# A change to a kernel

A Trainium2 kernel in Tile for eight cores. Each change is traced through the code before it is run; then its result is given, and at the end why.

## The inputs

From the reference program:

~~~python
D_MODEL = 1024
BATCH = 1
SEQ = 1024
DEPTH = 1
N_HEADS_A = 16
N_KV_A = 2
HEAD_DIM_A = 64
GROUP_A = N_HEADS_A // N_KV_A
CMP_BLOCK = 32
CMP_STRIDE = 16
CMP_HIDDEN = 128
SEL_BLOCK = 64
SEL_TOPK = 16
WINDOW = 512
Q_BLOCK = 128
N_HEADS_R = 4
KEY_DIM_R = 128
VAL_DIM_R = 256
RET_CHUNK = 128
D_FF = ((8 * D_MODEL + 767) // 768) * 256
ROPE_THETA = 10000.0
EPS = 1e-6
NEG = -1e30
BIG = 1e9
W_Q_A = N_HEADS_A * HEAD_DIM_A
W_KV_A = 3 * 2 * N_KV_A * HEAD_DIM_A
W_G_A = 3 * N_HEADS_A
W_Q_R = N_HEADS_R * KEY_DIM_R
W_K_R = N_HEADS_R * KEY_DIM_R
W_V_R = N_HEADS_R * VAL_DIM_R
W_G_R = N_HEADS_R * VAL_DIM_R
W_MERGE = 2 * D_MODEL
IN_WIDTHS = (W_Q_A, W_KV_A, W_G_A, W_Q_R, W_K_R, W_V_R, W_G_R, W_MERGE)
IN_SPLITS = tuple(int(v) for v in np.cumsum(IN_WIDTHS)[:-1])
N_IN = sum(IN_WIDTHS)
kernel_name = "nsa_retention_gated_hybrid_block"
_drawn_inputs = setup_float32
def setup_float32(seed: int = 0) -> dict:
    key = jax.random.key(0)
    ks = jax.random.split(key, 20)
    f32 = jnp.float32
    L = DEPTH
    nrm = lambda k, shape, s: jax.random.normal(k, shape, f32) * s
    gain = lambda k: 1.0 + 0.1 * jax.random.normal(k, (L, D_MODEL), f32)
    cmp_in = CMP_BLOCK * HEAD_DIM_A
    return {
        "x": jax.random.normal(ks[0], (BATCH, SEQ, D_MODEL), f32),
        "g_pre_mix": gain(ks[1]),
        "w_in": nrm(ks[2], (L, D_MODEL, N_IN), D_MODEL ** -0.5),
        "cmp_pos_k": nrm(ks[3], (L, CMP_BLOCK, HEAD_DIM_A), 0.1),
        "cmp_w1_k": nrm(ks[4], (L, cmp_in, CMP_HIDDEN), cmp_in ** -0.5),
        "cmp_w2_k": nrm(ks[5], (L, CMP_HIDDEN, HEAD_DIM_A), CMP_HIDDEN ** -0.5),
        "cmp_pos_v": nrm(ks[6], (L, CMP_BLOCK, HEAD_DIM_A), 0.1),
        "cmp_w1_v": nrm(ks[7], (L, cmp_in, CMP_HIDDEN), cmp_in ** -0.5),
        "cmp_w2_v": nrm(ks[8], (L, CMP_HIDDEN, HEAD_DIM_A), CMP_HIDDEN ** -0.5),
        "w_branch_a": nrm(ks[9], (L, N_HEADS_A * HEAD_DIM_A, D_MODEL), (N_HEADS_A * HEAD_DIM_A) ** -0.5),
        "w_branch_b": nrm(ks[10], (L, N_HEADS_R * VAL_DIM_R, D_MODEL), (N_HEADS_R * VAL_DIM_R) ** -0.5),
        "w_out": nrm(ks[11], (L, D_MODEL, D_MODEL), D_MODEL ** -0.5),
        "g_post_mix": gain(ks[12]),
        "g_pre_ffn": gain(ks[13]),
        "w_ffn_gate": nrm(ks[14], (L, D_MODEL, D_FF), D_MODEL ** -0.5),
        "w_ffn_up": nrm(ks[15], (L, D_MODEL, D_FF), D_MODEL ** -0.5),
        "w_ffn_down": nrm(ks[16], (L, D_FF, D_MODEL), D_FF ** -0.5),
        "g_post_ffn": gain(ks[17]),
    }
def setup_float32(seed=0):
    import zlib
    import numpy as np
    out = dict(_drawn_inputs(seed))
    spreads = {}
    factors = {'cmp_pos_k': 8.0}
    for name, (base, spread) in spreads.items():
        noise = np.random.default_rng([zlib.crc32(name.encode()), seed]).standard_normal(out[name].shape)
        drawn = base * np.exp(spread * noise) if base else spread * noise
        out[name] = __import__('jax').numpy.asarray(drawn.astype(out[name].dtype))
    for name, factor in factors.items():
        out[name] = (out[name] * factor).astype(out[name].dtype)
    return out
def setup_inputs():
    return {k: jnp.asarray(v).astype(jnp.bfloat16) for k, v in setup_float32(0).items()}
~~~

## The kernel

This version passes the check below. Parts that the changes do not touch are left out, as marked.

~~~python
from contextlib import ExitStack
import numpy as np
import ml_dtypes
import concourse.bass as bass
import concourse.tile as tile
from concourse.kernels.custom_comms.operand import DstId, remote_transfer
from concourse.libnrt import PhysicalAddress, get_dma_mask_from_physical, logical_to_physical_core_id
from concourse import mybir
BF = mybir.dt.bfloat16
F32 = mybir.dt.float32
ACT = mybir.ActivationFunctionType
ALU = mybir.AluOpType
AX = mybir.AxisListType
GROUPS = [list(range(8))]
NPBF = ml_dtypes.bfloat16
S = 1024
D = 1024
P = 128
KT = 8
NT = 8
# ... lines 21 to 34 left out
def _tables():
    pos = np.arange(S, dtype=np.float64)
# ... lines 37 to 67 left out
    t = np.arange(S)
    valid = (n[None, :] * 16 + 31 <= t[:, None]) & (n[None, :] < 63)
    mc = np.where(valid, 0.0, NEG)
    mcq = mc.reshape(NT, P, 64).transpose(1, 0, 2)
    mcq = np.concatenate([mcq, np.broadcast_to(m_edge_q[:, None], (P, NT, P))], 2).reshape(P, NT * 192)
    mck = np.full((P, NT, P), NEG)
    mck[:64] = mc.T.reshape(64, NT, P)
    mck = mck.reshape(P, NT * P)
# ... lines 76 to 89 left out
def kernel(tc, ins, outs):
# ... lines 91 to 97 left out
    w_in = ins["w_in"][0].rearrange("(k p) c -> p k c", p=P)
    pid = nc.sync.partition_id()
    grp = nc.sync.snap(pid // 4)
    tg = nc.sync.snap(pid % 4)
    half = nc.sync.snap(pid % 2)
    with ExitStack() as es:
        ENG = mybir.EngineType
        es.enter_context(tc.manual_schedule(engines={ENG.PE, ENG.DVE, ENG.Activation, ENG.Pool}))
# ... lines 106 to 115 stand in the diff
        at = aes.enter_context(tc.sbuf_pool(name="at", bufs=1))
        tmp = aes.enter_context(tc.sbuf_pool(name="atmp", bufs=2))
        fr = fes.enter_context(tc.sbuf_pool(name="fr", bufs=1))
        ftm = fes.enter_context(tc.sbuf_pool(name="ftm", bufs=2))
        tc.swap_default_side()
        nhalf = con.tile([P, 1], F32, name="nhalf")
        nc.gpsimd.memset(nhalf[:], -0.5)
        x2 = []
        for t in range(2):
            xt = fr.tile([P, D], BF, name="x2_%d" % t)
            nc.sync.dma_start(out=xt[:], in_=x[bass.ds(tg * 256 + t * P, P), :])
            x2.append(xt)
# ... lines 128 to 153 left out
        def load(out, in_):
# ... lines 155 to 157 left out
            stream.append(d)
        def wload(pool, src):
            t = pool.tile([P, 8, 1024], BF, name="wch")
            for k in range(src.shape[1]):
                load(t[:, k, 0:src.shape[2]], src[:, k, :])
# ... lines 163 to 172 left out
        load_qk(256, O_KR + grp * 256)
        mcm = at.tile([P, NT * 192 + NT * P], BF, name="mcm")
        load(mcm[:], d_mc[:, :])
        mcq = mcm[:, 0:NT * 192]
        mck = mcm[:, NT * 192:]
        for k in (0, 2, 4, 6):
            load(c1[:, k:k + 2, 512:1024], w_in[:, k:k + 2, bass.ds(O_VR + grp * 512, 512)])
        xown = con.tile([P, D], BF, name="xown")
# ... lines 181 to 191 stand in the diff
        warm_up(7)
        ks_a = at.tile([67, S], BF, name="ks_a")
        kw_a = at.tile([67, S], BF, name="kw_a")
        kcm_a = at.tile([67, P], BF, name="kcm_a")
        kcmh = at.tile([P, 64], BF, name="kcmh")
        vc_n = at.tile([P, 65], BF, name="vc_n")
        kvs = fr.tile([P, 772], BF, name="kvs")
        for b, t in ((0, kcm_a), (1, ks_a), (2, kw_a)):
# ... lines 200 to 205 left out
        nc.gpsimd.memset(vc_n[:], 0.0)
        nc.gpsimd.memset(vc_n[0:64, 64:65], 1.0)
        h2 = fr.tile([P, KT, 256], BF, name="h2")
# ... lines 209 to 211 left out
        kvr = at.tile([P, 4, 772], BF, name="kvr")
        qT = at.tile([P, S], BF, name="qT")
# ... lines 214 to 216 left out
        cc = ces.enter_context(tc.collective(replica_groups=GROUPS, shared_outs=[kvr[:], qT[:], rrv[:], vrv[:]], sems=4))
        passed = cc.remote_sem_update_broadcast(cc.sems[3]).ins
        def to_group(n, pieces, outs_):
            for arm in tc.SwitchCoreId([ENG.Pool]):
# ... lines 221 to 223 left out
                for m in range(4):
# ... lines 225 to 229 left out
                    for q, (dst, src) in enumerate(ps):
                        mask = sum(1 << e for e in range(4 * m + q * w, 4 * m + (q + 1) * w))
                        assert mask & free == mask
                        sends.append(remote_transfer(dst_ids=[DstId(rid=pa.rid, pnc=pa.pnc)], dma_engine_mask=mask, remote_sem=cc.sems[n].sem, src=src, dst=dst))
                cc.remote_dma_fused(sends)
            cc.wait_inc(cc.sems[n], 16, acquire=outs_)
        def rms_r(src, junk):
            ss = sm.tile([P, 1], F32, name="ss")
            nc.scalar.activation(out=junk, in_=src, func=ACT.Square, accum_out=ss[:])
            r = sm.tile([P, 1], F32, name="r")
            nc.vector.tensor_scalar(out=r[:], in0=ss[:], scalar1=1.0 / D, scalar2=EPS, op0=ALU.mult, op1=ALU.add)
            r2 = sm.tile([P, 1], F32, name="r2")
# ... lines 242 to 248 stand in the diff
        rr = [rms_r(x2[t][:], h2[:, 4 * t:4 * t + 4, :].rearrange("p a b -> p (a b)")) for t in range(2)]
        for t in range(2):
            nc.vector.tensor_scalar_mul(out=x2[t][:], in0=x2[t][:], scalar1=rr[t][:])
        for t in range(2):
            norm_t(x2[t], h2[:, :, t * P:(t + 1) * P], gpre[:, 0:8])
            if t == 0:
                warm_up(2)
        def pair(w, col, scale):
            pz = ps2.tile([P, 2, 256], F32, name="pz", tag="sp")
            for u in range(2):
                for k in range(KT):
                    nc.tensor.matmul(pz[:, u, :], w[:, k, col + u * P:col + (u + 1) * P], h2[:, k, :], start=(k == 0), stop=(k == KT - 1))
            zb = ftm.tile([P, 2, 256], BF, name="zb")
# ... lines 262 to 268 stand in the diff
            t2 = ftm.tile([P, 2, 256], BF, name="t2")
            nc.vector.tensor_mul(t2[:], pr[:], cs[:, 2 * tbl + 1, :].unsqueeze(1).to_broadcast([P, 2, 256]))
            return t1, t2
        def q_out(j, zb):
            t1, t2 = rope(zb, 0, r64)
            nc.vector.tensor_add(qsnd[:, 2 * j:2 * j + 2, :], t1[:], t2[:])
# ... lines 275 to 296 stand in the diff
        nc.vector.tensor_add(kvs[:, 256:512], t1[:, 1, :], t2[:, 1, :])
        to_group(0, lambda m, s_: [(kvr[:, s_, :], kvs[:])], [kvr[:]])
        zq0 = pair(c0, 256, 0.125)
        zq1 = pair(c0, 512, 0.125)
        q_out(0, zq0)
# ... lines 302 to 312 stand in the diff
                nc.tensor.matmul(pbz[a][:], cw1[lo:lo + 64, l, :], posT[lo:lo + 64, l:l + 1], start=(l == 0), stop=(l == 31))
        hb = at.tile([P, 2], F32, name="hb")
        for a in range(2):
            nc.vector.tensor_copy(hb[:, a:a + 1], pbz[a][:])
        def v4(t):
            return t.rearrange("p (a b) -> p a b", a=4)
        kcT = at.tile([P, 64, 16], BF, name="kcT")
        ksh = at.tile([P, S], BF, name="ksh")
        kwh = at.tile([P, S], BF, name="kwh")
        qa = at.tile([67, 2, S], BF, name="qa")
# ... lines 323 to 329 stand in the diff
                src = kcT[lo:lo + 64, 0:63, l] if l < 16 else kcT[lo:lo + 64, 1:64, l - 16]
                nc.tensor.matmul(ph[a][:], cw1[lo:lo + 64, l, :], src, start=(l == 0), stop=(l == 31))
        zr1 = pair(c1, 256, 1.0)
        hx = at.tile([P, 2, 63], F32, name="hx")
        for a in range(2):
            nc.vector.tensor_scalar_add(out=hx[:, a, :], in0=ph[a][:], scalar1=hb[:, a:a + 1])
        hq = at.tile([P, 2, 63], F32, name="hq")
        nc.vector.tensor_mul(hq[:], hx[:], hx[:])
        nc.vector.tensor_scalar(out=hq[:], in0=hq[:], scalar1=0.044715, scalar2=1.0, op0=ALU.mult, op1=ALU.add)
        nc.vector.tensor_mul(hq[:], hq[:], hx[:])
        hth = at.tile([P, 2, 63], F32, name="hth")
        nc.scalar.activation(out=hth[:], in_=hq[:], func=ACT.Tanh, scale=float(np.sqrt(2.0 / np.pi)))
# ... lines 342 to 350 stand in the diff
        nc.vector.tensor_scalar_mul(out=kcmh[64:128, 0:63], in0=pk[:], scalar1=0.5)
        nc.vector.tensor_scalar_mul(out=vc_n[0:63, 0:64], in0=pk2[:], scalar1=0.5)
        for h in range(2):
            nc.vector.tensor_copy(qa[0:64, h, :], qT[64 * h:64 * h + 64, :])
        hTo = con.tile([P, KT, P], BF, name="hTo")
        rsend = con.tile([P, NT, P], BF, name="rsend")
        ysend = con.tile([P, NT, P], BF, name="ysend")
# ... lines 358 to 364 stand in the diff
        own = []
        def own_stats():
            own.append(rms_r(xown[:], x2[0][:]))
# ... lines 368 to 374 stand in the diff
            return ins[name][0].rearrange("(k p) c -> p k c", p=P)
        ret_t = {}
# ... lines 377 to 384 stand in the diff
            inn = tmp.tile([P, P], BF, name="inn")
            nc.vector.tensor_mul(inn[:], pi, rt[:, 0:P])
            qs = kn = None
            if i > 0:
                qs = tmp.tile([P, P], BF, name="qs")
                nc.gpsimd.tensor_tensor(out=qs[:], in0=qr_i, in1=rt[:, P:2 * P], op=ALU.mult)
# ... lines 391 to 407 stand in the diff
                    nc.vector.scalar_tensor_tensor(out=R[:], in0=R[:], scalar=rt[:, 2 * P + 1:2 * P + 2], in1=pu, op0=ALU.mult, op1=ALU.add)
                nc.scalar.copy(out=Rb[:], in_=R[:])
        nms = []
        for b in range(2):
            nm = at.tile([P, 2, 67], BF, name="nm%d" % b)
            nc.gpsimd.memset(nm[:], 0.0)
            nms.append(nm)
        def j_first(i):
            return max(0, i - 4)
        def max_pass(i):
            qsl = slice(i * P, (i + 1) * P)
            W = (i + 1) * P
            j0 = j_first(i)
            nm = nms[i % 2]
            pmx = tmp.tile([P, 2, 4], F32, name="pmx")
            segs = []
            for u, c in enumerate(range(0, W, 512)):
                n = min(512, W - c)
                o = nm[:, :, 65:66] if W <= 512 else pmx[:, :, u:u + 1]
                segs.append([(ks_a, ksh, c, n, mdq if c + n == W else None, n - P, o)])
            cmp_seg = (kcm_a, kcmh, 0, 64, mcq[:, i * 192:i * 192 + (192 if i > j0 + 3 else 64)], 0, nm[:, :, 64:65])
            if i - j0 == 4:
                segs.append([(kw_a, kwh, (j0 + 1) * P, 512, mdq, 384, pmx[:, :, 2:3])])
                segs.append([cmp_seg, (kw_a, kwh, j0 * P, P, True, 0, pmx[:, :, 3:4])])
            else:
                segs.append([(kw_a, kwh, 0, W, mdq, W - P, nm[:, :, 66:67])])
                segs.append([cmp_seg])
            def step(seg):
                ps = ps2.tile([P, 2, 512], F32, name="smx", tag="sp")
                b = 0
                for ka, kh, c, n, mk, mo, o in seg:
                    if mk is not None and mk is not True:
                        mw = mk.shape[1]
                        for h in range(2):
                            nc.tensor.matmul(ps[:, h, b + mo:b + mo + mw], ident, mk, start=True, stop=False, skip_group_check=True)
                    nc.tensor.matmul(ps[:, 0, b:b + n], qT[0:64, qsl], ka[0:64, c:c + n], start=(mk is None), stop=True, skip_group_check=True)
                    nc.tensor.matmul(ps[:, 1, b:b + n], qT[64:128, qsl], kh[64:128, c:c + n], start=(mk is None), stop=True, skip_group_check=True)
                    b += n
                b = 0
# ... lines 447 to 471 stand in the diff
                for u, (ka, j, mk) in enumerate(gr_):
                    nc.tensor.matmul(st[:, u], ka[:, j * P:(j + 1) * P], qa[:, :, qsl], start=True, stop=(mk != 3))
                    if mk == 3:
                        nc.tensor.matmul(st[:, u], ident, mck[:, qsl].unsqueeze(1).to_broadcast([P, 2, P]), start=False, stop=True)
                nc.scalar.activation(out=pt_all[:, g0:g0 + len(gr_)], in_=st[:, 0:len(gr_)], func=ACT.Exp)
                for u, (ka, j, mk) in enumerate(gr_):
                    v = pt_all[:, g0 + u]
                    if mk == 1:
                        nc.gpsimd.affine_select(out=v, in_=v, compare_op=ALU.is_ge, fill=0.0, base=0, pattern=[[0, 2], [1, P]], channel_multiplier=-1)
                    elif mk == 2:
# ... lines 482 to 497 stand in the diff
            po = pos.pop(i)
            sm6 = sm.tile([P, 3, 2], F32, name="sm6")
            nc.vector.tensor_scalar_max(out=sm6[:], in0=po[:, :, :, 64], scalar1=1e-30)
            rc6 = sm.tile([P, 3, 2], F32, name="rc6")
            nc.vector.reciprocal(rc6[:], sm6[:])
            sc6 = sm.tile([P, 3, 2], F32, name="sc6")
            nc.vector.tensor_mul(sc6[:], rc6[:], vrv[:, i // 2, (i % 2) * 134 + 128:(i % 2) * 134 + 134].rearrange("p (h b) -> p b h", b=3))
            yv = tmp.tile([P, 6, 64], BF, name="yv")
            nc.vector.tensor_tensor(out=yv[:], in0=po[:].rearrange("p b h d -> p (b h) d")[:, :, 0:64],
                                    in1=sc6[:].rearrange("p b h -> p (b h)").unsqueeze(2).to_broadcast([P, 6, 64]), op=ALU.mult)
            yvs[i] = yv
# ... lines 509 to 515 stand in the diff
        thm = con.tile([P, 16, P], BF, name="thm")
        sg = con.tile([P, D], BF, name="sg")
        def merge_gate(j):
# ... lines 519 to 525 stand in the diff
                    nc.tensor.matmul(pz[:, u, :], wm[f // 8][:, k, (f % 8) * P:(f % 8 + 1) * P], hTo[:, k, :], start=(k == 0), stop=(k == KT - 1))
                if u == 3:
                    nc.scalar.activation(out=thm[:, j * 4:(j + 1) * 4, :], in_=pz[:], func=ACT.Tanh, scale=0.5)
            return [lambda u=u: step(u) for u in range(4)]
        def ret_gate(hf):
# ... lines 531 to 537 stand in the diff
                if u == 3:
                    th = tmp.tile([P, 512], BF, name="th")
                    nc.scalar.activation(out=th[:], in_=pz[:], func=ACT.Tanh, scale=0.5)
                    nc.vector.scalar_tensor_tensor(out=sg[:, hf * 512:(hf + 1) * 512], in0=th[:], scalar=1.0, in1=pz[:], op0=ALU.add, op1=ALU.mult)
            return [lambda u=u: step(u) for u in range(4)]
        ret_all = con.tile([P, 8, P], BF, name="ret_all")
        yaT = con.tile([P, 8, P], BF, name="yaT")
        yr = con.tile([P, D], BF, name="yr")
        yrT = con.tile([P, KT, P], BF, name="yrT")
        ret_n = []
        def ret_stats():
            for h in range(4):
                rv = ret_all[:, 2 * h:2 * h + 2, :].rearrange("p a b -> p (a b)")
# ... lines 551 to 554 left out
                rs = sm.tile([P, 1], F32, name="rs")
                nc.vector.tensor_scalar(out=rs[:], in0=mv[:, 1:2], scalar1=EPS, scalar2=4.0, op0=ALU.add, op1=ALU.mult)
                rs2 = sm.tile([P, 1], F32, name="rs2")
                nc.gpsimd.tensor_tensor(out=rs2[:], in0=rs[:], in1=nhalf[:], op=ALU.pow)
                ret_n.append((rv, mv, rs2))
        def ret_gated(h):
            rv, mv, rs2 = ret_n[h]
            rn = tmp.tile([P, 256], BF, name="rn")
# ... lines 563 to 618 stand in the diff
                fes.close()
                wp2 = es.enter_context(tc.sbuf_pool(name="wp2", bufs=2, reuse_waits="tile"))
                wgr = wload(wp, w_in[:, :, O_GR:O_GR + 1024])
                wm = [wload(wp, w_in[:, :, O_M + j * 1024:O_M + (j + 1) * 1024]) for j in range(2)]
                wb = wload(wp, rows("w_branch_b"))
                wa = wload(wp, rows("w_branch_a"))
                up_d, gate_d, down_d = rows("w_ffn_up"), rows("w_ffn_gate"), rows("w_ffn_down")
                fcol = half * (HT * P)
                wgu0 = [wload(wp2, d[:, :, bass.ds(fcol, 1024)]) for d in (gate_d, up_d)]
                fill = ret_gate(0) + ret_gate(1) + merge_gate(0) + merge_gate(1) + merge_gate(2) + merge_gate(3)
# ... lines 629 to 644 stand in the diff
        for n, d in enumerate((gate_d, up_d)):
            for k in (0, 4):
                load(wgu1[:, k:k + 4, n * 384:n * 384 + 384], d[:, k:k + 4, bass.ds(fcol + 1024, 384)])
        wd = [wload(wp, down_d[:, bass.ds(half * HT, 8), :])]
        aes.close()
        tmp = es.enter_context(tc.sbuf_pool(name="tmp2", bufs=2, reuse_waits="tile"))
        con = es.enter_context(tc.sbuf_pool(name="back", bufs=1, reuse_waits="tile"))
        gpm = con.tile([P, D], BF, name="gpm")
# ... lines 653 to 655 left out
        mixT = con.tile([P, KT, P], BF, name="mixT")
        mb = con.tile([P, KT, P], F32, name="mb")
        def branch(w, src, j, gate0, dst):
            pb_ = ps2.tile([P, 4, P], F32, name="pb_", tag="sp")
            for u in range(4):
                f = j * 4 + u
                for k in range(KT):
                    nc.tensor.matmul(pb_[:, u, :], w[:, k, f * P:(f + 1) * P], src[:, k, :], start=(k == 0), stop=(k == KT - 1))
# ... lines 664 to 666 left out
        wd.append(wload(wp, down_d[:, bass.ds(half * HT + 8, HT - 8), :]))
        for j in range(2):
            ma = tmp.tile([P, 4, P], F32, name="ma")
            branch(wa, yaT, j, 0, ma[:])
            nc.vector.tensor_add(mixT[:, j * 4:j * 4 + 4, :], ma[:], mb[:, j * 4:j * 4 + 4, :])
        def rms_halves(hs, scale, eps):
            ss = sm.tile([P, 2], F32, name="ss2")
            for n, h_ in enumerate(hs):
# ... lines 675 to 683 left out
        def post(pz, gb, res, dst):
            r = rms_halves(pz, 1.0 / D, 4 * EPS)
            t0 = tmp.tile([P, 512], BF, name="t0")
            nc.vector.scalar_tensor_tensor(out=t0[:], in0=pz[0], scalar=r[:], in1=gb[:, 0:512], op0=ALU.mult, op1=ALU.mult)
            u1 = tmp.tile([P, 512], BF, name="u1")
            nc.scalar.activation(out=u1[:], in_=pz[1], func=ACT.Copy, scale=r[:])
            nc.vector.tensor_add(dst[:, 0:512], t0[:], res[:, 0:512])
# ... lines 691 to 697 stand in the diff
        x1 = con.tile([P, D], BF, name="x1")
        post([p[:] for p in pmx], gpm, xown, x1)
        hT2 = [con.tile([P, KT + 1, P], BF, name="hT_own"), con.tile([P, KT + 1, P], BF, name="hT_oth")]
        fT2 = [con.tile([P, HT, P], BF, name="fT%d" % n) for n in range(2)]
        psnd = con.tile([P, D], BF, name="psnd")
        prcv = con.tile([P, D], BF, name="prcv")
        xg = [con.tile([P, 2, D], BF, name="xg%d" % n) for n in range(4)]
        ces = ExitStack()
        cc3 = ces.enter_context(tc.collective(replica_groups=GROUPS, shared_outs=[hT2[1][:], prcv[:]] + [t[:] for t in xg], sems=6))
        def to_partner(n, out, in_):
            for arm in tc.SwitchCoreId([mybir.EngineType.Pool], n=128):
                me = arm.pa.phys
                to = PhysicalAddress.from_phys(me ^ 1)
                cc3.remote_dma(out, in_, remote_sem=cc3.sems[n], pid=to.pnc, routing_id=to.rid, dma_engine_mask=get_dma_mask_from_physical(me, me ^ 1))
            cc3.wait_inc(cc3.sems[n], 16, acquire=[out])
        pth = [ps2.tile([P, 4, P], BF, name="pth%d" % n, tag="sp") for n in range(2)]
        for k in range(KT):
            nc.tensor.transpose(pth[k // 4][:, k % 4, :], x1[:, k * P:(k + 1) * P], ident)
        nc.vector.tensor_tensor(out=hT2[0][:, 0:4, :], in0=pth[0][:], in1=gpre[:, 8:12].unsqueeze(2).to_broadcast([P, 4, P]), op=ALU.mult)
        nc.vector.tensor_tensor(out=hT2[0][:, 4:8, :], in0=pth[1][:], in1=gpre[:, 12:16].unsqueeze(2).to_broadcast([P, 4, P]), op=ALU.mult)
        r2 = rms_halves([x1[:, 0:512], x1[:, 512:1024]], 1.0 / D, EPS)
        diag = con.tile([P, P], BF, name="diag")
        nc.vector.tensor_scalar_mul(out=diag[:], in0=ident, scalar1=r2[:])
# ... lines 721 to 727 stand in the diff
        def gate_up(n, f0, cnt, between=None):
            pgu = ps2.tile([P, 2, 4, P], F32, name="pgu", tag="sp")
            for a in range(2):
                for u in range(cnt):
                    f = f0 + u
                    for k in range(KT):
                        w = wgu0[a][:, k, f * P:(f + 1) * P] if f < 8 else wgu1[:, k, a * 384 + (f - 8) * P:a * 384 + (f - 7) * P]
                        nc.tensor.matmul(pgu[:, a, u, :], w, hT2[n][:, k, :], start=(k == 0), stop=(k == KT - 1))
                if between is not None:
                    between()
                    between = None
            rb = hT2[n][:, KT:KT + 1, :].to_broadcast([P, cnt, P])
            gs = tmp.tile([P, 2, 4, P], BF, name="gs")
            for a in range(2):
                nc.vector.tensor_tensor(out=gs[:, a, 0:cnt], in0=pgu[:, a, 0:cnt], in1=rb, op=ALU.mult)
            th = tmp.tile([P, 4, P], BF, name="thf")
            nc.scalar.activation(out=th[:, 0:cnt], in_=gs[:, 0, 0:cnt], func=ACT.Tanh, scale=0.5)
            gu = tmp.tile([P, 4, P], BF, name="gu")
# ... lines 746 to 752 stand in the diff
                    w = wd[0][:, k, hs] if k < 8 else wd[1][:, k - 8, hs]
                    nc.tensor.matmul(pf[hf][:], fT2[n][:, k, :], w, start=(k == 0), stop=(k == HT - 1 and extra is None))
                if extra is not None:
                    nc.tensor.matmul(pf[hf][:], ident, extra[:, hs], start=False, stop=True)
            return pf
        gate_up(0, 0, 4, factor)
        gate_up(1, 0, 4)
# ... lines 760 to 762 left out
        pf = down(1)
        nc.scalar.copy(out=psnd[:, 0:512], in_=pf[0][:])
        nc.vector.tensor_copy(psnd[:, 512:1024], pf[1][:])
        to_partner(1, prcv[:], psnd[:])
        gate_up(0, 8, 3)
        pf = down(0, prcv)
        xo = con.tile([P, D], BF, name="xo")
        post([p[:] for p in pf], gpf, x1, xo)
        for arm in tc.SwitchCoreId([ENG.Pool]):
# ... lines 772 to 774 left out
            if rank:
                to = PhysicalAddress.from_phys(phys(0))
                cc3.remote_dma(xg[rank // 2][:, rank % 2, :], xo[:], remote_sem=cc3.sems[2 + rank // 2], pid=to.pnc, routing_id=to.rid, dma_engine_mask=get_dma_mask_from_physical(me, phys(0)))
            else:
                for g_ in range(4):
                    inc = sum(get_dma_mask_from_physical(phys(r), me).bit_count() for r in (2 * g_, 2 * g_ + 1) if r)
                    cc3.wait_inc(cc3.sems[2 + g_], inc, acquire=[xg[g_][:]])
# ... lines 782 to 789 left out
~~~

## The check

Each version is built for the chip and then run in the instruction-level simulator with its race detector on. The run must end, and the outputs must be finite and agree with the reference within bounds. A version can fail by a data race, a semaphore race, a deadlock, NaN or inf, wrong values, a read of memory that it has not written, or a refusal by the build. The simulator fills memory that was never written with NaN and refuses most reads of bytes that still belong to an earlier tile. Tile gives a tile its slot at its first write; tiles of one tag take their slots in the order in which the code first writes them, while other ready work may be reordered; a deadlock over slots is found when the kernel is built. The race detector takes semaphore waits and drains, with what follows from them, as order. Queue order serves between TensorE's matmuls and transposes, except in the row-tile case below; on another engine it does not order a compute instruction's write after an earlier compute instruction's read, whatever the distance. It also counts as data races, when nothing orders them, two engines on one PSUM bank and 32-partition quadrant, reads included; two matmuls from different row tiles of one tiling mode into one bank and quadrant; and two Pool instructions in which different Q7 cores both read or both write the same 16 partitions, the cores being counted from each operand's start partition. A wait on an engine's compute instruction covers its earlier compute instructions. Most reads of SBUF or PSUM bytes last written under another tensor's name are refused, padding included.

## Change 1, to the kernel above

~~~diff
--- before.py
+++ after.py
@@ -106,10 +106,13 @@
         con = es.enter_context(tc.sbuf_pool(name="con", bufs=1))
         wp = es.enter_context(tc.sbuf_pool(name="wp", bufs=5))
         sm = es.enter_context(tc.sbuf_pool(name="sm", bufs=4))
-        ps1 = es.enter_context(tc.psum_pool(name="ps1", bufs=2))
-        ps2 = es.enter_context(tc.psum_pool(name="ps2", bufs=2))
-        psf = es.enter_context(tc.psum_pool(name="psf", bufs=1))
-        pso = es.enter_context(tc.psum_pool(name="pso", bufs=1))
+        ps2 = es.enter_context(tc.psum_pool(name="ps2", bufs=3))
+        psa = es.enter_context(tc.psum_pool(name="psa", bufs=1))
+        psb = es.enter_context(tc.psum_pool(name="psb", bufs=1))
+        turn = []
+        def mm(shape, dt, name):
+            turn.append(0)
+            return (psa if len(turn) % 2 else psb).tile(shape, dt, name=name, tag="mm")
         aes = ExitStack()
         fes = ExitStack()
         tc.swap_default_side()
@@ -181,11 +184,11 @@
         load(xown[:], x[bass.ds(tg * 256 + grp * P, P), :])
         rt = con.tile([P, 2 * P + 2], F32, name="rt")
         load(rt[:], d_rt[bass.ds(pid, 1), :, :].rearrange("a p f -> (a p) f"))
-        pg = ps1.tile([P, 16], BF, name="pg", tag="mm")
+        pg = mm([P, 16], BF, "pg")
         nc.tensor.transpose(pg[:], gn[:], ident[0:16, 0:16])
         gpre = con.tile([P, 16], F32, name="gpre")
         nc.vector.tensor_copy(gpre[:], pg[:])
-        warm = ps1.tile([P, 512], F32, name="warm", tag="mm")
+        warm = mm([P, 512], F32, "warm")
         def warm_up(n):
             for _ in range(n):
                 nc.tensor.matmul(warm[:], ident, mats[:, 0:512], start=True, stop=True)
@@ -242,7 +245,7 @@
             nc.gpsimd.tensor_tensor(out=r2[:], in0=r[:], in1=nhalf[:], op=ALU.pow)
             return r2
         def norm_t(xs, dst, gcol):
-            pt = ps1.tile([P, KT, P], BF, name="pt", tag="mm")
+            pt = mm([P, KT, P], BF, "pt")
             for k in range(KT):
                 nc.tensor.transpose(pt[:, k, :], xs[:, k * P:(k + 1) * P], ident)
             nc.vector.tensor_tensor(out=dst, in0=pt[:], in1=gcol.unsqueeze(2).to_broadcast([P, KT, P]), op=ALU.mult)
@@ -262,7 +265,7 @@
             nc.scalar.mul(out=zb[:], in_=pz[:], mul=scale)
             return zb
         def rope(zb, tbl, rot):
-            pr = ps1.tile([P, 2, 256], F32, name="pr", tag="mm")
+            pr = mm([P, 2, 256], F32, "pr")
             nc.tensor.matmul(pr[:], rot, zb[:], start=True, stop=True)
             t1 = ftm.tile([P, 2, 256], BF, name="t1")
             nc.vector.tensor_mul(t1[:], zb[:], cs[:, 2 * tbl, :].unsqueeze(1).to_broadcast([P, 2, 256]))
@@ -275,22 +278,22 @@
         def r_out(j, zb):
             t1, t2 = rope(zb, 1, r128)
             nc.vector.tensor_add(rsnd[:, :, j * 256:(j + 1) * 256], t1[:], t2[:])
-        def v_out(t, pool, tag):
-            pz = pool.tile([P, 512], F32, name="pzv", tag=tag)
+        def v_out(t):
+            pz = ps2.tile([P, 512], F32, name="pzv", tag="sp")
             for k in range(KT):
                 nc.tensor.matmul(pz[:], h2[:, k, t * P:(t + 1) * P], c1[:, k, 512:1024], start=(k == 0), stop=(k == KT - 1))
             nc.scalar.copy(out=vsnd[:, :, t, 0:128], in_=pz[:].rearrange("p (s c) -> p s c", s=4))
-        def kv_nat(t, pool, tag):
-            pz = pool.tile([P, 152], F32, name="pzn", tag=tag)
+        def kv_nat(t):
+            pz = ps2.tile([P, 152], F32, name="pzn", tag="sp")
             for k in range(KT):
                 nc.tensor.matmul(pz[:], h2[:, k, t * P:(t + 1) * P], c0[:, k, 768:920], start=(k == 0), stop=(k == KT - 1))
             nc.vector.tensor_copy(kvs[:, 512 + t * 130:512 + (t + 1) * 130].rearrange("p (o d) -> p o d", o=2)[:, :, 0:64], pz[:, 0:128].rearrange("p (o d) -> p o d", o=2))
             th = ftm.tile([P, 24], F32, name="thga")
             nc.scalar.activation(out=th[:], in_=pz[:, 128:152], func=ACT.Tanh, scale=0.5)
             nc.vector.tensor_scalar(out=vsnd[:, :, t, 128:134], in0=th[:].rearrange("p (s c) -> p s c", s=4), scalar1=0.5, scalar2=0.5, op0=ALU.mult, op1=ALU.add)
-        kv_nat(0, psf, "fl")
+        kv_nat(0)
         zkv = pair(c0, 0, 1.0)
-        kv_nat(1, pso, "pov")
+        kv_nat(1)
         t1, t2 = rope(zkv, 0, r64)
         nc.scalar.copy(out=kvs[64:128, 0:256], in_=zkv[64:128, 0, :])
         nc.vector.tensor_add(kvs[0:64, 0:256], t1[0:64, 0, :], t2[0:64, 0, :])
@@ -302,11 +305,11 @@
         q_out(1, zq1)
         to_group(1, lambda m, s_: [(qT[:, s_ * 256:(s_ + 1) * 256], qsnd[:, m, :])], [qT[:]])
         zr0 = pair(c1, 0, 1.0)
-        pp = ps1.tile([P, 32], BF, name="pp", tag="mm")
+        pp = mm([P, 32], BF, "pp")
         nc.tensor.transpose(pp[:], pn[:].rearrange("l a d -> l (a d)"), ident[0:32, 0:32])
         posT = at.tile([P, 32], BF, name="posT")
         nc.vector.tensor_copy(posT[:], pp[:])
-        pbz = [ps1.tile([P, 1], F32, name="pbz%d" % a, tag="mm") for a in range(2)]
+        pbz = [mm([P, 1], F32, "pbz%d" % a) for a in range(2)]
         for l in range(32):
             for a in range(2):
                 lo = 64 * a
@@ -323,7 +326,7 @@
         nc.vector.tensor_copy(v4(kcT[:].rearrange("p n m -> p (n m)")), kvr[:, :, 0:256])
         nc.vector.tensor_copy(v4(ks_a[0:64, :]), kvr[0:64, :, 256:512])
         nc.vector.tensor_copy(v4(ksh[64:128, :]), kvr[0:64, :, 256:512])
-        ph = [ps1.tile([P, 63], F32, name="ph%d" % a, tag="mm") for a in range(2)]
+        ph = [mm([P, 63], F32, "ph%d" % a) for a in range(2)]
         for l in range(32):
             for a in range(2):
                 lo = 64 * a
@@ -342,9 +345,9 @@
         nc.vector.tensor_copy(v4(kw_a[0:64, :]), kvr[64:128, :, 256:512])
         hid = at.tile([P, 2, 63], BF, name="hid")
         nc.vector.scalar_tensor_tensor(out=hid[:], in0=hth[:], scalar=1.0, in1=hx[:], op0=ALU.add, op1=ALU.mult)
-        pk = ps1.tile([64, 63], F32, name="pk", tag="mm")
+        pk = mm([64, 63], F32, "pk")
         nc.tensor.matmul(pk[:], cw2[:, 0, :], hid[:, 0, :], start=True, stop=True)
-        pk2 = ps1.tile([63, 64], F32, name="pk2", tag="mm")
+        pk2 = mm([63, 64], F32, "pk2")
         nc.tensor.matmul(pk2[:], hid[:, 1, :], cw2[:, 1, :], start=True, stop=True)
         nc.vector.tensor_copy(v4(kwh[64:128, :]), kvr[64:128, :, 256:512])
         nc.vector.tensor_scalar_mul(out=kcm_a[0:64, 0:63], in0=pk[:], scalar1=0.5)
@@ -358,7 +361,7 @@
         R = at.tile([P, P], F32, name="R")
         Rb = at.tile([P, P], BF, name="Rb")
         def rest_v1():
-            v_out(1, pso, "pov")
+            v_out(1)
             to_group(2, lambda m, s_: [(rrv[:, s_, :], rsnd[:, m // 2, :]), (vrv[:, s_, :], vsnd[:, m].rearrange("p t f -> p (t f)"))], [rrv[:], vrv[:]])
             cc.wait_inc(cc.sems[3], passed.remote_sem_inc(), acquire=[vrv[:]])
             ces.close()
@@ -368,7 +371,7 @@
         def own_norm():
             nc.vector.tensor_scalar_mul(out=x2[0][:], in0=xown[:], scalar1=own[0][:])
             norm_t(x2[0], hTo[:], gpre[:, 0:8])
-        extras = [lambda: r_out(0, zr0), lambda: v_out(0, psf, "fl"), lambda: r_out(1, zr1), rest_v1, own_norm]
+        extras = [lambda: r_out(0, zr0), lambda: v_out(0), lambda: r_out(1, zr1), rest_v1, own_norm]
         def slot(i):
             return 4 * (i % 2) + i // 2
         def rows(name):
@@ -377,8 +380,8 @@
         def retention_a(i):
             o = (i % 2) * P
             qr_i, kr_i = rrv[:, i // 2, o:o + P], rrv[:, i // 2, 256 + o:256 + o + P]
-            ra = ps1.tile([P, 4, P], F32, name="ra", tag="mm")
-            pi, pu, pkt = ra[:, 0, :], ra[:, 1, :], ra[:, 2, :].bitcast(BF)[:, 0:P]
+            ra = psa.tile([P, 2, P], F32, name="ra", tag="mm")
+            pi, pkt = ra[:, 0, :], ra[:, 1, :].bitcast(BF)[:, 0:P]
             nc.tensor.matmul(pi, kr_i, qr_i, start=True, stop=True)
             if i < NT - 1:
                 nc.tensor.transpose(pkt, kr_i, ident)
@@ -391,17 +394,19 @@
             if i < NT - 1:
                 kn = tmp.tile([P, P], BF, name="kn")
                 nc.scalar.activation(out=kn[:], in_=pkt, func=ACT.Copy, scale=rt[:, 2 * P:2 * P + 1])
-            ret_t[i] = (pu, inn, qs, kn)
+            ret_t[i] = (inn, qs, kn)
         def retention_b(i):
-            pu, inn, qs, kn = ret_t.pop(i)
+            inn, qs, kn = ret_t.pop(i)
             vr_i = vrv[:, i // 2, (i % 2) * 134:(i % 2) * 134 + P]
-            po = ps1.tile([P, P], F32, name="po", tag="mm")
-            nc.tensor.matmul(po[:], inn[:], vr_i, start=True, stop=(i == 0))
+            rb = psa.tile([P, 2, P], F32, name="rb", tag="mm")
+            po, pu = rb[:, 0, :], rb[:, 1, :]
+            nc.tensor.matmul(po, inn[:], vr_i, start=True, stop=(i == 0))
             if i > 0:
-                nc.tensor.matmul(po[:], qs[:], Rb[:], start=False, stop=True)
-            nc.scalar.copy(out=rsend[:, slot(i), :], in_=po[:])
+                nc.tensor.matmul(po, qs[:], Rb[:], start=False, stop=True)
             if i < NT - 1:
                 nc.tensor.matmul(pu, kn[:], vr_i, start=True, stop=True)
+            nc.scalar.copy(out=rsend[:, slot(i), :], in_=po)
+            if i < NT - 1:
                 if i == 0:
                     nc.vector.tensor_copy(R[:], pu)
                 else:
@@ -447,25 +452,26 @@
                 for ka, kh, c, n, mk, mo, o in seg:
                     nc.vector.tensor_reduce(out=o, in_=ps[:, :, b:b + n], axis=AX.X, op=ALU.max, negate=True)
                     b += n
-            def last():
+            def combine():
                 if W > 512:
                     nc.vector.tensor_tensor(out=nm[:, :, 65:67], in0=pmx[:, :, 0::2], in1=pmx[:, :, 1::2], op=ALU.min)
                 if i == 0:
                     nc.vector.tensor_scalar_min(out=nm[:, :, 64:65], in0=nm[:, :, 64:65], scalar1=1e29)
-                pm = ps1.tile([67, 2, P], BF, name="pm", tag="mm")
+            def put():
+                pm = psa.tile([67, 2, P], BF, name="pm", tag="mm")
                 for h in range(2):
                     nc.tensor.transpose(pm[:, h, :], nm[:, h, :], ident)
                 nc.scalar.copy(out=qa[64:67, :, qsl], in_=pm[64:67, :, :])
-            return [lambda sg_=sg_: step(sg_) for sg_ in segs] + [last]
+            return [lambda sg_=sg_: step(sg_) for sg_ in segs] + [combine, put]
         pts = {}
         def scores(i):
             qsl = slice(i * P, (i + 1) * P)
             j0 = j_first(i)
-            tiles = [(ks_a, j, 1 if j == i else 0) for j in range(i + 1)]
-            tiles += [(kw_a, j, 1 if j == i else (2 if j == i - 4 else 0)) for j in range(j0, i + 1)]
-            tiles += [(kcm_a, 0, 3)]
+            tiles = [(kw_a, i, 1), (ks_a, i, 1), (kcm_a, 0, 3)]
+            tiles += [(kw_a, j, 2 if j == i - 4 else 0) for j in range(j0, i)]
+            tiles += [(ks_a, j, 0) for j in range(i)]
             pt_all = tmp.tile([P, 14, 2, P], BF, name="pt_all")
-            pts[i] = pt_all
+            pts[i] = pt_all, [[u for u, t in enumerate(tiles) if t[0] is ka] for ka in (kcm_a, ks_a, kw_a)], tiles
             def step(g0):
                 gr_ = tiles[g0:g0 + 4]
                 st = ps2.tile([P, 4, 2, P], F32, name="st", tag="sp")
@@ -482,16 +488,14 @@
                         nc.gpsimd.affine_select(out=v, in_=v, compare_op=ALU.is_gt, fill=0.0, base=0, pattern=[[0, 2], [-1, P]], channel_multiplier=1)
             return [lambda g0=g0: step(g0) for g0 in range(0, len(tiles), 4)]
         def values(i):
-            pt_all = pts.pop(i)
-            j0 = j_first(i)
-            ncmp = i + 1 + i - j0 + 1
-            po = pso.tile([P, 3, 2, 65], F32, name="pov")
-            for h in range(2):
-                for j in range(i + 1):
-                    nc.tensor.matmul(po[:, 1, h, :], pt_all[:, j, h, :], kvr[:, j // 2, 512 + (j % 2) * 130:577 + (j % 2) * 130], start=(j == 0), stop=(j == i))
-                for j in range(j0, i + 1):
-                    nc.tensor.matmul(po[:, 2, h, :], pt_all[:, i + 1 + j - j0, h, :], kvr[:, j // 2, 577 + (j % 2) * 130:642 + (j % 2) * 130], start=(j == j0), stop=(j == i))
-                nc.tensor.matmul(po[:, 0, h, :], pt_all[:, ncmp, h, :], vc_n[:], start=True, stop=True)
+            pt_all, us, tiles = pts.pop(i)
+            po = psb.tile([P, 3, 2, 65], F32, name="pov", tag="mm")
+            for b in (0, 2, 1):
+                for h in range(2):
+                    for u in us[b]:
+                        j = tiles[u][1]
+                        v = vc_n[:] if b == 0 else kvr[:, j // 2, 447 + b * 65 + (j % 2) * 130:512 + b * 65 + (j % 2) * 130]
+                        nc.tensor.matmul(po[:, b, h, :], pt_all[:, u, h, :], v, start=(u == us[b][0]), stop=(u == us[b][-1]))
             pos[i] = po
         pos = {}
         def weigh(i):
@@ -509,7 +513,7 @@
         yvs = {}
         def y_out(i):
             yv = yvs.pop(i)
-            py = ps1.tile([P, P], F32, name="py", tag="mm")
+            py = psa.tile([P, P], F32, name="py", tag="mm")
             for b in range(3):
                 nc.tensor.matmul(py[:], yv[:, 2 * b:2 * b + 2, :].rearrange("p h d -> p (h d)"), ident, start=(b == 0), stop=(b == 2))
             nc.scalar.copy(out=ysend[:, slot(i), :], in_=py[:])
@@ -519,7 +523,7 @@
             box = []
             def step(u):
                 if u == 0:
-                    box.append(psf.tile([P, 4, P], F32, name="pm4", tag="fl"))
+                    box.append(psb.tile([P, 4, P], F32, name="pm4", tag="mm"))
                 pz = box[0]
                 f = j * 4 + u
                 for k in range(KT):
@@ -531,7 +535,7 @@
             box = []
             def step(u):
                 if u == 0:
-                    box.append(psf.tile([P, 512], F32, name="pgr", tag="fl"))
+                    box.append(psb.tile([P, 512], F32, name="pgr", tag="mm"))
                 pz = box[0]
                 for k in (2 * u, 2 * u + 1):
                     nc.tensor.matmul(pz[:], hTo[:, k, :], wgr[:, k, hf * 512:(hf + 1) * 512], start=(k == 0), stop=(k == KT - 1))
@@ -563,56 +567,56 @@
             nc.vector.tensor_scalar(out=rn[:], in0=rv, scalar1=mv[:, 0:1], scalar2=rs2[:], op0=ALU.subtract, op1=ALU.mult)
             nc.vector.tensor_mul(yr[:, h * 256:(h + 1) * 256], rn[:], sg[:, h * 256:(h + 1) * 256])
         def yr_t():
-            ptr = ps1.tile([P, KT, P], BF, name="ptr", tag="mm")
+            ptr = ps2.tile([P, KT, P], BF, name="ptr", tag="sp")
             for k in range(KT):
                 nc.tensor.transpose(ptr[:, k, :], yr[:, k * P:(k + 1) * P], ident)
             nc.scalar.copy(out=yrT[:], in_=ptr[:])
         segs = max_pass(0)
         segs[0]()
+        extras.pop(0)()
         segs[1]()
-        extras.pop(0)()
         segs[2]()
         extras.pop(0)()
+        segs[3]()
         own_stats()
-        segs[3]()
         fill = list(extras)
-        gates = None
         rets = {2: [0, 1], 3: [2, 3], 4: [4, 5], 5: [6, 7]}
         for i in range(NT):
-            a_, b_ = scores(i), (max_pass(i + 1) if i + 1 < NT else [])
-            last = b_.pop() if b_ else None
-            r_ = list(rets.get(i, []))
+            a_, b_ = scores(i), (max_pass(i + 1) if i + 1 < NT else [None, None])
+            combine, put = b_[-2:]
+            b_ = b_[:-2]
+            todo = []
+            for r in rets.get(i, []):
+                todo += [lambda r=r: retention_a(r), lambda r=r: retention_b(r)]
+            if i > 0:
+                todo.insert(min(2, len(todo)), lambda: y_out(i - 1))
             for n in range(max(len(a_), len(b_))):
+                if n < len(b_):
+                    b_[n]()
                 if n < len(a_):
                     a_[n]()
-                if n in (1, 2) and fill:
+                if todo:
+                    todo.pop(0)()
+                if n > 0 and fill:
                     fill.pop(0)()
-                if n < len(b_):
-                    b_[n]()
-                if n == 0 and r_:
-                    retention_a(r_[0])
-                if n == 0 and i > 0:
-                    weigh(i - 1)
-                if n == 2 and len(r_) > 1:
-                    retention_b(r_[0])
-                    retention_a(r_[1])
-                    r_.pop(0)
                 if i == 7 and n == 0:
+                    cc2.wait_inc(cc2.sems[0], a2a_inc, acquire=[ret_all[:]])
                     ret_stats()
                 if i == 7 and n > 1:
                     ret_gated(2 * n - 4)
                     ret_gated(2 * n - 3)
-            if r_:
-                retention_b(r_[0])
-            if fill:
-                fill.pop(0)()
-            if i > 0:
-                y_out(i - 1)
-            if last:
-                last()
-            values(i)
+            if combine:
+                combine()
+            while todo:
+                todo.pop(0)()
+                if fill and todo:
+                    fill.pop(0)()
             if fill and i > 1:
                 fill.pop(0)()
+            values(i)
+            if put:
+                put()
+            weigh(i)
             if i == 1:
                 for f in fill:
                     f()
@@ -629,16 +633,14 @@
             if i == 3:
                 cc2 = ces.enter_context(tc.collective(replica_groups=GROUPS, shared_outs=[ret_all[:], yaT[:]], sems=2))
                 def a2b(n, out, in_):
-                    inc = cc2.remote_dma_broadcast_einops(out, in_, remote_sem=cc2.sems[n], rearrange="R p S f -> S p R f")
-                    cc2.wait_inc(cc2.sems[n], inc, acquire=[out])
+                    return cc2.remote_dma_broadcast_einops(out, in_, remote_sem=cc2.sems[n], rearrange="R p S f -> S p R f")
             if i == 5:
-                a2b(0, ret_all[:], rsend[:])
+                a2a_inc = a2b(0, ret_all[:], rsend[:])
         for f in fill:
             f()
-        weigh(NT - 1)
+        y_out(NT - 1)
+        cc2.wait_inc(cc2.sems[1], a2b(1, yaT[:], ysend[:]), acquire=[yaT[:]])
         yr_t()
-        y_out(NT - 1)
-        a2b(1, yaT[:], ysend[:])
         ces.close()
         wo = wload(wp, rows("w_out"))
         wgu1 = wp.tile([P, 8, 1024], BF, name="wch")
@@ -691,7 +693,7 @@
             t1 = tmp.tile([P, 512], BF, name="tt1")
             nc.vector.tensor_mul(t1[:], u1[:], gb[:, 512:1024])
             nc.vector.tensor_add(dst[:, 512:1024], t1[:], res[:, 512:1024])
-        pmx = [psf.tile([P, 512], F32, name="pmx0", tag="fl"), pso.tile([P, 512], F32, name="pmx1", tag="pov")]
+        pmx = [psa.tile([P, 512], F32, name="pmx0", tag="mm"), psb.tile([P, 512], F32, name="pmx1", tag="mm")]
         for hf in range(2):
             for k in range(KT):
                 nc.tensor.matmul(pmx[hf][:], mixT[:, k, :], wo[:, k, hf * 512:(hf + 1) * 512], start=(k == 0), stop=(k == KT - 1))
@@ -721,7 +723,7 @@
         ones = con.tile([P, P], BF, name="ones")
         nc.gpsimd.memset(ones[:], 1.0)
         def factor():
-            pr2 = psf.tile([P, P], F32, name="pr2", tag="fl")
+            pr2 = psa.tile([P, P], F32, name="pr2", tag="mm")
             nc.tensor.matmul(pr2[:], ones[:], diag[:], start=True, stop=True)
             nc.scalar.copy(out=hT2[0][:, KT, :], in_=pr2[:])
             to_partner(0, hT2[1][:], hT2[0][:])
@@ -746,7 +748,7 @@
             nc.vector.tensor_mul(gu[:, 0:cnt], gs[:, 0, 0:cnt], gs[:, 1, 0:cnt])
             nc.vector.scalar_tensor_tensor(out=fT2[n][:, f0:f0 + cnt, :], in0=th[:, 0:cnt], scalar=1.0, in1=gu[:, 0:cnt], op0=ALU.add, op1=ALU.mult)
         def down(n, extra=None):
-            pf = [psf.tile([P, 512], F32, name="pf0", tag="fl"), pso.tile([P, 512], F32, name="pf1", tag="pov")]
+            pf = [psa.tile([P, 512], F32, name="pf0", tag="mm"), psb.tile([P, 512], F32, name="pf1", tag="mm")]
             for hf in range(2):
                 hs = slice(hf * 512, (hf + 1) * 512)
                 for k in range(HT):
~~~

### Trace

1. The hunks in order.
 - Pools: ps1, psf and pso go. ps2 gets 3 bufs, and psa and psb have 1 each. `mm()` alternates psa (odd calls) and psb (even calls), tag "mm".
 - pg, warm, pt, pr, pp, pbz, ph, pk, pk2 now come from `mm`.
 - `v_out` and `kv_nat` take ps2, tag "sp".
 - `retention_a`/`retention_b`: `pu` moves from tile `ra` to tile `rb`, both in psa. The copy to `rsend` moves after the `pu` matmul.
 - `max_pass`: `last` is split into `combine` and `put`, so the returned list grows by one.
 - `scores`/`values`: new tile order, index lists `us`, and `pov` in psb.
 - `y_out` uses psa, gate tiles use psb, `ptr` uses ps2.
 - The prologue and main loop are rescheduled: `todo` list, `weigh(i)` right after `values(i)`, and the wait on `cc2.sems[0]` moved to i=7.
 - Tail: pmx, pr2 and pf use psa/psb.

2. PSUM space. The largest "sp" tile is `st` [P,4,2,P] F32 = 4 KiB, two banks. 3×2 + 1 + 1 = 8 banks. The Trainium skill's PSUM page gives 8 banks of 2 KiB. `pov` is 3·2·65·4 = 1560 bytes, `pt` in BF is 2048 bytes, `pm4` 2048 bytes. Each fits its bank.

3. `mm` turns before the loop: pg 1 (psa), warm 2 (psb), pt 3 (psa), pt 4 (psb), pr 5, 6, 7 (psa, psb, psa), pp 8 (psb), pbz0 9 (psa), pbz1 10 (psb), ph0 11 (psa), ph1 12 (psb), pk 13 (psa), pk2 14 (psb).
 Is `warm` still written after a later psb tile takes the slot? The last `warm_up(2)` runs at `t == 0`, before the second `pt`. No.
 The interleaved pairs pbz and ph use row tiles at 0 and 64. Each pair sits in two different banks, so the row-tile rule for one bank is not met. Closed by the odd/even numbers.

4. Can a gate tile hold psb across `values`, closing a slot cycle? `box[0]` lives for four fill steps, and `values(i)` needs the same single slot. Pops per trip are counted from i=2 (24 steps loaded at i=1):
 - i=2: 7 tiles, so len(a_)=2; `max_pass(3)` has W=512, so 3 segments. The loop has 3 trips and pops fill at n=1,2: two. `todo` is [a0,b0,y_out,a1,b1]; three go in the loop and two remain. The `while` runs a1 with one fill pop (todo still nonempty), then b1 with none. The `if fill and i>1` pop makes four.
 - i=3,4,5: b_ has 4 segments, so 4 trips and three pops. One `todo` item remains and brings no pop. The final pop makes four.
 - i=6: 4 trips, `todo` empty; 3+1=4.
 - i=7: a_ has 4 steps (14 tiles), b_ is empty; 3+1=4.
 Every group of four ends before `values(i)`, and `weigh(i)` reads `pov` before the next group. No cycle over psb.

5. psa: `ra` is read in `retention_a` itself, `rb` in `retention_b`, `py` in `y_out`, and `pm` in `put`. Each user finishes its reads in its own closure before the next first write, so no cycle. In `rb` the `po` group has stopped before `pu` starts; `first_mm` clears bits and not data, so `po` survives until the copy.

6. `values` indices. b=1: 447+65=512 to 577; b=2: 577 to 642. These match the removed slices. `us` is built in the order (kcm_a, ks_a, kw_a), matching b=0,1,2. The six groups in the bank run one after another, each start to stop. `mk` 1 stays on j=i and 2 on j=i-4. Nothing wrong.

7. Collective. `a2a_inc` is set at i==5 after `rets[5]` is drained by `while todo`, so all eight `rsend` slots are written. The wait at i=7, n=0 stands before `ret_stats()`, the first reader of `ret_all`. `sems[1]` is separate, and both waits precede `ces.close()`. `weigh(0)` reads `vrv`: at i=0 the fill pops are `r_out(1)` at n=1 and `rest_v1` at n=2, so its acquire is written earlier. Closes.

8. The prologue for query tile 0. What does `max_pass(0)` return? i=0, W=128: `range(0, 128, 512)` gives one segment. `i - j0` is 0, so the else branch adds two. Three steps, then `+ [combine, put]`: indices 0,1,2 are steps, 3 is `combine`, 4 is `put`.
 The new calls are `segs[0]()`, `extras.pop(0)()`, `segs[1]()`, `segs[2]()`, `extras.pop(0)()`, `segs[3]()`, `own_stats()`, `fill = list(extras)`.
 Formerly `segs[3]` was `last`, with transpose and copy. Now it is only `combine`, which clamps `nm[:, :, 64:65]`. `segs[4]` is called nowhere.

9. Does anything else run `put` for tile 0? In the loop `combine, put = b_[-2:]` comes from `max_pass(i + 1)`, so the trip i=0 runs `put` for tile 1, and later trips for 2 to 7. `segs` is not used after the prologue. Tile 0 never gets it.

10. Who writes `qa[64:67, :, 0:128]` otherwise? `qa` is `at.tile([67, 2, S], BF)`. The two printed writers are `tensor_copy(qa[0:64, h, :], qT[64 * h:64 * h + 64, :])`, rows 0 to 63 only, and `nc.scalar.copy(out=qa[64:67, :, qsl], ...)` inside `put`. The code between the allocation of `qa` and the loop is printed or in the diff, and it holds no memset of `qa`. The memsets of `nm` fill a different tile.

11. The reader: `scores(0)` step 0 runs at i=0, n=0: `nc.tensor.matmul(st[:, u], ka[:, j * P:(j + 1) * P], qa[:, :, qsl], ...)` with qsl = 0:128 and all 67 partitions. Rows 64 to 66 are contracted. The read precedes even the `put` of tile 1. Could a zero in the key rows 64 to 66 hide it? Zero times NaN is NaN, so no. The bytes hold the fill; were they read as filled, NaN would go into `st`, then through Exp into `pt_all`, `pov` and `ysend`.

12. Tail: pmx, pr2 and pf each take psa or psb after the previous user's reads. `factor` allocates `pr2` after `post` has read pmx0 and before `down(1)`. `yr_t` in ps2 reads `yr`, finished at i=7, n=3 by `ret_gated(2)` and `ret_gated(3)`. No second fault.

13. Weighing. Slots, banks, fill counts and semaphores close in steps 2 to 7 and 12. The dropped `segs[4]` is certain on every schedule: the first score matmul reads three rows of `qa` that nothing has written. The root is a read of unwritten memory, and any NaN that followed would be its consequence. The forecast is a failure at that read, with NaN as the alternative label.

Verdict before the run: it reads memory that it has not written, or goes out of bounds (chance of passing: 3 in 100).

### Result

The version read memory that it had not written, or went out of bounds.

~~~text
concourse.bass_interp.WorkerFailure: Worker process crashed during simulation: 5 (exit code 1), 6 (exit code 1), 7 (exit code 1), 8 (exit code 1)
Worker 5 raised RuntimeError: Attempt to read data for sbuf tensor qa_1491 (id: 61) accessed memory that's partially uninitialized
(The other workers' errors are in this exception's `raised`, and on stderr.)
~~~

## Trying a fix

Steps 8 to 11 found this fault. The message names `qa_1491` on worker 5: it is `qa`, whose rows 64 to 66 of tile 0 `scores(0)` reads. The prologue must call `segs[4]()`, the `put` of tile 0, after `segs[3]()`, its `combine`.

~~~diff
--- before.py
+++ after.py
@@ -579,4 +579,5 @@
         extras.pop(0)()
         segs[3]()
+        segs[4]()
         own_stats()
         fill = list(extras)
~~~

`put` reads `nm` after the clamp and fills rows 64 to 66 of columns 0 to 127 before the first score matmul. Its `pm` takes psa after the `pr` of `r_out(0, zr0)`, and the copy frees it before `y_out(0)`, so no slot cycle arises. Tiles 1 to 7 already get their `put` from the loop. What remains is a race in the new schedule that the early stop hid; the trace shows none. Chance of passing: 88 in 100.

The patched version passed the check.

The run confirms that the dropped `put` of tile 0 was the one fault that stopped this version; the patched version was not run on a chip. The patch cures the fault. It gives up no part of the change. Beyond the data path of tile 0 it adds only the turn of `pm` in the single slot of psa. No other place needs mending, since the loop calls `put` for tiles 1 to 7. The patch is one hunk, so the run tested it alone.

## Why change 1 failed

The deciding rule comes from the stated check: bytes that nothing has written may not be read as an operand of a plain matmul. Before the change, `last` held the clamp and the transpose with its copy in one closure, so the prologue's `segs[3]()` did both for tile 0. By the code a chip would be harmed too: the scores of tile 0 would take leftover bytes in place of its negated maxima (not run).

The trace in hindsight. The forecast before the first run was right, by the true cause. Steps 8 to 11 decided it: `segs[4]` uncalled, no other writer of the three rows, a 67-partition read.

Step 1 places `weigh(i)` "right after `values(i)`". For i below 7 the new code calls `put()`, the `put` of tile i + 1, between the two. `put` uses psa and `pov` is in psb, so the closing on psb in step 4 stands.

Step 3 is incomplete: its list of "`mm` turns before the loop" ends at "pk2 14 (psb)". The first `extras.pop(0)()` runs `r_out(0, zr0)` before the loop, so its `pr` is turn 15, in psa.

Step 10 says the code up to the loop "is printed or in the diff"; part of `ret_stats` is left out. It is called only at i = 7, after the read.

The fill counts recount to six groups of four. Step 4's "`todo` empty" at i = 6 holds only after the first trip: `todo` starts there with `y_out(5)`, popped at n = 0, which leaves the count of four unchanged. The pass of the patched version supports the closings on banks, slots and semaphores. The NaN path of step 11 was not seen, because the run stopped at the read.

To carry over. When a closure in a returned list is split in two, recount every caller that picks by index, here the prologue's `segs[3]()`, and check that the piece which writes the shared tile is still called for the first tile.
